# A change to a kernel

A Trainium2 kernel in raw Bass for eight cores. Each change is traced through the code before it is run; then its result is given, and at the end why.

## The inputs

From the reference program:

~~~python
D_MODEL = 1024
BATCH = 8
SEQ = 2048
DEPTH = 2
NORM_EPS = 1e-6
FFN_HALF = 0.5
D_FF = 2816
A_HEAD_DIM = 64
A_WIDTH = D_MODEL // 2
A_HEADS = A_WIDTH // A_HEAD_DIM
W_LORA = 64
A_LORA = 64
G_LORA = 128
GN_EPS = 64e-5
A_PROJ = 3 * A_WIDTH + W_LORA + A_LORA + G_LORA
A_SPLITS = (A_WIDTH, 2 * A_WIDTH, 3 * A_WIDTH, 3 * A_WIDTH + W_LORA,
            3 * A_WIDTH + W_LORA + A_LORA)
B_WIDTH = D_MODEL // 2
B_BLOCKS = 8
B_BLOCK_DIM = B_WIDTH // B_BLOCKS
CONV_WIDTH = 4
LRU_C = 8.0
IN_PROJ = A_PROJ + 2 * B_WIDTH
C_HEAD_DIM = 64
C_HEADS = D_MODEL // C_HEAD_DIM
C_WIDTH = C_HEADS * C_HEAD_DIM
Q_BLOCK = 128
def setup_inputs(seed: int = 0) -> dict:
    key = jax.random.key(seed)
    keys = iter(jax.random.split(key, 64))
    f32 = jnp.float32
    def nrm(shape, scale):
        return scale * jax.random.normal(next(keys), shape, f32)
    def gain(n):
        return 1.0 + nrm((n,), 0.05)
    def ffn_params(prefix, d):
        d[prefix + "_pre_g"] = gain(D_MODEL)
        d[prefix + "_post_g"] = gain(D_MODEL)
        d[prefix + "_w_in"] = nrm((D_MODEL, 2 * D_FF), D_MODEL ** -0.5)
        d[prefix + "_w_out"] = nrm((D_FF, D_MODEL), D_FF ** -0.5)
    d = {"x": nrm((BATCH, SEQ, D_MODEL), 1.0)}
    ffn_params("l0_ffn1", d)
    d["l0_mix_pre_g"] = gain(D_MODEL)
    d["l0_mix_post_g"] = gain(D_MODEL)
    d["l0_w_in"] = nrm((D_MODEL, IN_PROJ), D_MODEL ** -0.5)
    d["l0_mu"] = jax.random.uniform(next(keys), (A_PROJ,), f32, 0.0, 1.0)
    d["l0_w0"] = jnp.linspace(-6.0, -1.0, A_WIDTH, dtype=f32) + nrm((A_WIDTH,), 0.1)
    d["l0_w2"] = nrm((W_LORA, A_WIDTH), 0.1)
    d["l0_a0"] = nrm((A_WIDTH,), 0.1)
    d["l0_a2"] = nrm((A_LORA, A_WIDTH), A_LORA ** -0.5)
    d["l0_g2"] = nrm((G_LORA, A_WIDTH), G_LORA ** -0.5)
    d["l0_k_k"] = 0.85 + nrm((A_WIDTH,), 0.02)
    d["l0_k_a"] = 1.0 + nrm((A_WIDTH,), 0.02)
    d["l0_r_k"] = nrm((A_HEADS, A_HEAD_DIM), 0.1)
    d["l0_lnx_g"] = gain(A_WIDTH)
    d["l0_lnx_b"] = nrm((A_WIDTH,), 0.02)
    d["l0_conv_w"] = nrm((CONV_WIDTH, B_WIDTH), CONV_WIDTH ** -0.5)
    d["l0_conv_b"] = nrm((B_WIDTH,), 0.02)
    d["l0_gate_a_w"] = nrm((B_BLOCKS, B_BLOCK_DIM, B_BLOCK_DIM), B_BLOCK_DIM ** -0.5)
    d["l0_gate_a_b"] = nrm((B_WIDTH,), 0.02)
    d["l0_gate_x_w"] = nrm((B_BLOCKS, B_BLOCK_DIM, B_BLOCK_DIM), B_BLOCK_DIM ** -0.5)
    d["l0_gate_x_b"] = nrm((B_WIDTH,), 0.02)
    a_pow = jax.random.uniform(next(keys), (B_WIDTH,), f32, 0.9, 0.999) ** (1.0 / LRU_C)
    d["l0_lambda"] = jnp.log(a_pow) - jnp.log1p(-a_pow)
    d["l0_w_out"] = nrm((A_WIDTH + B_WIDTH, D_MODEL), (A_WIDTH + B_WIDTH) ** -0.5)
    ffn_params("l0_ffn2", d)
    ffn_params("l1_ffn1", d)
    d["l1_mix_pre_g"] = gain(D_MODEL)
    d["l1_mix_post_g"] = gain(D_MODEL)
    d["l1_w_qkv"] = nrm((D_MODEL, 3 * C_WIDTH), D_MODEL ** -0.5)
    d["l1_w_out"] = nrm((C_WIDTH, D_MODEL), C_WIDTH ** -0.5)
    ffn_params("l1_ffn2", d)
    return d
~~~

## The kernel

This version passes the check below. Parts that the changes do not touch are left out, as marked.

~~~python
import math
from contextlib import ExitStack
import numpy as np
import concourse.bass as bass
import concourse.mybir as mybir
from concourse.bass_utils import run_bass_kernel_spmd
F32 = mybir.dt.float32
BF16 = mybir.dt.bfloat16
AF = mybir.ActivationFunctionType
ALU = mybir.AluOpType
AX = mybir.AxisListType
SEQ = 2048
DM = 1024
DFF = 2816
NJ = 22
NORM_EPS = 1e-6
GN_EPS = 64e-5
NEG_EXP_HALF = -0.6065306597126334
N_CORES = 8
HS = (slice(0, 64), slice(64, 128))
class Sig:
    def __init__(self, name, sem, known):
        self.name, self.sem, self.known = name, sem, known
        self.n, self.at = 0, {}
    def inc(self, key, by=1):
        self.n += by
        self.at[key] = self.n
        return self.sem, by
    def __call__(self, key):
        return self.sem, (1 if self.known is None else self.known[key])
class Sigs:
    def __init__(self, nc, es, known):
        self.nc, self.es, self.known, self.all = nc, es, known, {}
    def __call__(self, name):
        if name not in self.all:
            sem = self.es.enter_context(self.nc.semaphore("s_" + name))
            self.all[name] = Sig(name, sem, None if self.known is None else self.known[name])
        return self.all[name]
class Eng:
    def __init__(self, e):
        self.e, self.past = e, {}
    def wait_ge(self, sem, value):
        if self.past.get(sem.name, 0) < value:
            self.past[sem.name] = value
            self.e.wait_ge(sem, value)
class Background:
    def __init__(self, out):
        self.out, self.q = out, []
    def add(self, chain, period=2):
        self.q.append([chain, period, period])
    def step(self, item):
        for st in item[0]:
            if st is None:
                return
            self.out.append(st)
        self.q.remove(item)
    def tick(self):
        for item in list(self.q):
            item[2] -= 1
            if item[2] <= 0:
                item[2] = item[1]
                self.step(item)
    def drain(self):
        while self.q:
            for item in list(self.q):
                self.step(item)
def ffn_order(k, ffns):
    out = []
    bg = Background(out)
    jobs = [2 * f + b for f in ffns for b in range(2)]
    def pre(ji):
        for sb in range(2):
            n = k.norm("ht", (ji, sb))
            yield ("sq", n, "x", (ji, sb))
            yield None
            yield ("stat", n)
            yield None
            yield ("std", n)
            yield None
            yield ("ht", n, ji, sb, 0)
            yield None
            yield ("ht", n, ji, sb, 1)
    def post(ji):
        for sb in range(2):
            n = k.norm("post", (("f", ji, sb), 7))
            yield ("sq", n, "y", (ji, sb))
            yield None
            yield ("stat", n)
            yield None
            yield ("std", n)
            yield None
            for d2 in range(4):
                if d2 > 0:
                    yield None
                yield ("post", n, ji, sb, d2)
# ... lines 96 to 114 left out
    return out
def up_index(ji, g, jj, sb):
    return ((ji * 2 + g) * 11 + jj) * 2 + sb
def down_index(ji, g, dc, sb):
    return ((ji * 2 + g) * 8 + dc) * 2 + sb
def act_square(k, n, src):
    if n >= 2:
        k.act.wait_ge(*k.s("stat")(n - 2))
    k.nc.scalar.activation(out=k.SQ[n % 2][:, :, :], in_=src, func=AF.Square).then_inc(*k.s("sq").inc(n))
def pe_stat(k, n):
    k.pe.wait_ge(*k.s("sq")(n))
    if n >= 2:
        k.pe.wait_ge(*k.s("std")(n - 2))
    for kc in range(8):
        mm = k.nc.tensor.matmul(k.PS[6 + n % 2][:, :], lhsT=k.ones_m[:, :], rhs=k.SQ[n % 2][:, kc, :],
                                start=(kc == 0), stop=(kc == 7))
    mm.then_inc(*k.s("stat").inc(n))
def act_std(k, n):
    k.act.wait_ge(*k.s("stat")(n))
    if n >= 2:
        k.act.wait_ge(*k.s(k.RSTD_USE[n - 2][0])(k.RSTD_USE[n - 2][1]))
    k.nc.scalar.activation(out=k.RSTD[n % 2][:, :], in_=k.PS[6 + n % 2][:, :], func=AF.Ln,
                           bias=k.eps[:, 0:1]).then_inc(*k.s("std").inc(n))
    k.act.wait_ge(*k.s("std")(n))
    k.nc.scalar.activation(out=k.RSTD[n % 2][:, :], in_=k.RSTD[n % 2][:, :], func=AF.Exp,
                           scale=-0.5).then_inc(*k.s("rstd").inc(n))
def pool_ffn(k, order):
    for st in order:
# ... lines 143 to 158 left out
def pe_ffn(k, order):
    pe, mm = k.pe, k.nc.tensor.matmul
    for st in order:
        if st[0] == "stat":
            pe_stat(k, st[1])
        elif st[0] == "up":
# ... lines 165 to 175 left out
            if i >= 2:
                pe.wait_ge(*k.s("gated")(i - 2))
            for kc in range(8):
                m = mm(k.PS[2 + i % 2][:, :], lhsT=win[:, kc, 128:256], rhs=ht[:, kc, cols],
                       start=(kc == 0), stop=(kc == 7))
            m.then_inc(*k.s("upm").inc(i))
        elif st[0] == "down":
# ... lines 183 to 186 left out
            pe.wait_ge(*k.s(f"wout{(q // 2) % 3}")(q // 2))
            pe.wait_ge(*k.s("gated")(up_index(ji, g, 10, sb)))
            if q >= 2 and ((q - 2) // 16) % 2 == 0:
                pe.wait_ge(*k.s("ycopy")(q - 2))
# ... lines 191 to 196 left out
def act_ffn(k, order):
    act, nc = k.act, k.nc
    for st in order:
# ... lines 200 to 213 left out
        elif st[0] == "up":
            i = up_index(*st[1:])
            act.wait_ge(*k.s("gate")(i))
            if i >= 2:
                act.wait_ge(*k.s("gated")(i - 2))
            nc.scalar.activation(out=k.SG[i % 2][:, :], in_=k.PS[i % 2][:, :],
                                 func=AF.Silu).then_inc(*k.s("silu").inc(i))
# ... lines 221 to 228 left out
def dve_ffn(k, order):
    dve, nc = k.dve, k.nc
    for st in order:
# ... lines 232 to 245 left out
        elif st[0] == "up":
# ... lines 247 to 253 left out
            nc.vector.tensor_tensor(out=k.ACTT[:, jj, sb * 512:(sb + 1) * 512], in0=k.SG[i % 2][:, :],
                                    in1=k.PS[2 + i % 2][:, :], op=ALU.mult).then_inc(*k.s("gated").inc(i))
        elif st[0] == "down" and st[2] == 1:
            _, ji, g, dc, sb = st
# ... lines 258 to 271 left out
def dve_post(k, n, yt, cols, tok, gi, d2, key, done, done_key):
    for dc in (2 * d2, 2 * d2 + 1):
        v = k.nc.vector.scalar_tensor_tensor(
            out=yt[:, dc, cols], in0=yt[:, dc, cols], scalar=k.gains[:, gi, dc:dc + 1],
            in1=k.RSTD[n % 2][:, :], op0=ALU.mult, op1=ALU.mult)
        v.then_inc(*k.s("post").inc((key, dc)))
    for dc in (2 * d2, 2 * d2 + 1):
        k.dve.wait_ge(*k.s("post")((key, dc)))
        v = k.nc.vector.tensor_tensor(out=k.XT[:, dc, tok:tok + 512], in0=k.XT[:, dc, tok:tok + 512],
                                      in1=yt[:, dc, cols], op=ALU.add)
    v.then_inc(*done.inc(done_key))
LRU_STEPS = ((("xb0", 0), -0.10), (("xb0", 1), -0.10), (("xb0", 2), -0.10), (("xb0", 3), -0.10),
# ... lines 284 to 303 left out
    for st, tb, c in out:
        if st in ("px", "pg", "lo"):
# ... lines 306 to 312 left out
def sp_spill(k):
    for tb in range(4):
        cols = slice(tb * 512, (tb + 1) * 512)
        for d2 in range(4):
            k.sp.wait_ge(*k.s("xadd")((tb // 2, tb % 2, d2)))
            for kc in (2 * d2, 2 * d2 + 1):
                k.nc.sync.dma_start(out=k.spill[:, kc, cols], in_=k.XT[:, kc, cols]
                                    ).then_inc(*k.s(f"spill{tb}").inc("all", 16))
def sp_lru(k):
    nc = k.nc
    nc.sync.dma_start(out=k.PL, in_=k.D["l0_pl"][:, :].rearrange("p (c n) -> p c n", c=4)).then_inc(*k.s("pl").inc(0, 16))
    nc.sync.dma_start(out=k.PH[:, :, :], in_=k.D["l0_ph"][:, :].rearrange("p (h n) -> p h n", h=4)
                      ).then_inc(*k.s("ph").inc(0, 16))
    nc.sync.dma_start(out=k.MUL[:, :], in_=k.D["l0_mul"][:, :]).then_inc(*k.s("mul").inc(0, 16))
    nc.sync.dma_start(out=k.LNG[:, :, :], in_=k.D["l0_lnx"][:, :].rearrange("p (n c) -> p n c", n=2)
                      ).then_inc(*k.s("lnx").inc(0, 16))
    nc.sync.wait_ge(*k.s("lnx")(0))
def pool_lru(k, order):
# ... lines 331 to 339 left out
    nc.gpsimd.dma_start(out=k.WA2[64:128, :], in_=k.D["l0_a2"][:, :]).then_inc(*k.s("a2").inc(0, 16))
    nc.gpsimd.dma_start(out=k.G2[:, :], in_=k.D["l0_g2"][:, :]).then_inc(*k.s("g2").inc(0, 16))
    for hs in HS:
        for dst, pat, cmp_, cm in ((k.M512, [[0, 8], [1, 64]], ALU.is_gt, 0), (k.MUS, [[0, 8], [1, 64]], ALU.is_gt, -1),
# ... lines 344 to 350 left out
    for hp in range(3):
        nc.gpsimd.dma_start(out=k.WH[hp], in_=k.D["l0_w_hp"][hp].rearrange("p (kc n) -> p kc n", kc=8)
                            ).then_inc(*k.s(f"wh{hp}").inc(0, 16))
    for st, tb, c in order:
# ... lines 355 to 371 left out
def pe_lru(k, order):
    pe, mm = k.pe, k.nc.tensor.matmul
    def to_bank(key):
        b, emptied = k.LFILL[key]
        if emptied is not None:
            pe.wait_ge(*k.s(emptied[0])(emptied[1]))
        return k.PS[b]
    for st, tb, c in order:
# ... lines 380 to 382 left out
        elif st in ("px", "pg"):
# ... lines 384 to 398 left out
        elif st == "xcb":
# ... lines 400 to 402 left out
            bank = to_bank(("ga", tb, c))
            mm(bank[:, :], lhsT=k.GAW[:, c, :], rhs=k.XCb[c], start=True, stop=True).then_inc(*k.s(f"lp{c}").inc((tb, "ga")))
            bank = to_bank(("gx", tb, c))
            mm(bank[:, :], lhsT=k.GXW[:, c, :], rhs=k.XCb[c], start=True, stop=True).then_inc(*k.s(f"lp{c}").inc((tb, "gx")))
def act_lru(k, order):
    act, f, oa, ov = k.act, k.nc.scalar.activation, k.s("oa"), k.s("ov")
    for st, tb, c in order:
        lp, la, lv, lg = (k.s(f"{x}{c % 4}") for x in ("lp", "la", "lv", "lg"))
        t = k.L[c % 4]
        bank = lambda name: k.PS[k.LFILL[(name, tb, c)][0]][:, :]
# ... lines 413 to 474 left out
    for st, tb, c in order:
# ... lines 476 to 544 left out
def dve_const(k):
# ... lines 546 to 554 left out
    v.memset(k.BLK[0:64, 0:64], 1.0)
    v.memset(k.BLK[64:128, 64:128], 1.0).then_inc(*ov.inc("blk"))
    dve.wait_ge(*ov("blk"))
    v.tensor_scalar(out=k.BLKM[:, :], in0=k.BLK[:, :], scalar1=1.0 / 64, scalar2=None, op0=ALU.mult)
    for hp in range(4):
# ... lines 560 to 562 left out
    for hp in range(4):
# ... lines 564 to 572 left out
    bg = Background(out)
    def chain(tb):
        n = k.norm("post", (("o", m, tb), 7))
        yield ("sq", n, tb)
        yield None
        yield ("stat", n)
        yield None
        yield ("std", n)
        yield None
        for d2 in range(4):
            if d2 > 0:
                yield None
            yield ("post", n, tb, d2)
    for tb in range(4):
        for dc in range(8):
# ... lines 588 to 593 left out
def pe_outproj(k, m, order):
    pe, mm = k.pe, k.nc.tensor.matmul
    for st in order:
        if st[0] == "stat":
            pe_stat(k, st[1])
        elif st[0] == "proj":
# ... lines 600 to 604 left out
            for kc in range(8):
                v = mm(k.PS[4 + i % 2][:, :], lhsT=k.WO[:, kc, dc * 128:(dc + 1) * 128],
                       rhs=k.OT[:, kc, tb * 512:(tb + 1) * 512], start=(kc == 0), stop=(kc == 7))
            v.then_inc(*k.s("oproj").inc(i))
def act_outproj(k, m, order):
    act = k.act
    for st in order:
# ... lines 612 to 617 left out
        elif st[0] == "proj":
            _, tb, dc = st
            i = (m * 4 + tb) * 8 + dc
            act.wait_ge(*k.s("oproj")(i))
            if tb >= 2:
                act.wait_ge(*k.s("oadd")((m, tb - 2, dc // 2)))
            k.nc.scalar.activation(out=k.YTO[tb % 2][:, dc, :], in_=k.PS[4 + i % 2][:, :],
                                   func=AF.Copy).then_inc(*k.s("oy").inc(i))
def dve_outproj(k, m, order):
    for st in order:
        if st[0] == "post":
            _, n, tb, d2 = st
            k.dve.wait_ge(*k.s("rstd")(n))
            if m == 0:
                k.dve.wait_ge(*k.s(f"xback{tb}")("all"))
            dve_post(k, n, k.YTO[tb % 2], slice(0, 512), tb * 512, k.GMIX[m] + 1, d2, ("o", m, tb),
                     k.s("oadd"), (m, tb, d2))
AUNITS = [(g, hp, kt) for g in range(4) for hp in range(8) for kt in range(4 * g + 3, -1, -1)]
AFIRST = {(g, hp): AUNITS.index((g, hp, 4 * g + 3)) for g in range(4) for hp in range(8)}
ALAST = {(g, hp): AUNITS.index((g, hp, 0)) for g in range(4) for hp in range(8)}
NW = 5
def mixer1_order(k):
    out = []
    bg = Background(out)
    k.ASQ_ON = {}
    def norm(what, g, use, on):
        k.AN_USE.append(use)
        n = len(k.AN_USE) - 1
        k.ASQ_ON[n] = on
        return n, [("asq", n, what, g, on), None, ("astat", n), None, ("arstd", n, g), None]
    def pre(g):
        n, steps = norm("x", g, ("aht", g), "act" if g == 0 else "pool")
        yield from steps
        for half in range(2):
            yield ("aht", n, g, half)
            yield None
        for blk in range(4):
            for tp in range(2):
                yield ("pv", g, blk, tp)
                yield None
        for hp in range(8):
            yield ("pk", g, hp)
            yield None
            yield ("pq", g, hp)
            yield None
    def post(g):
        on = "act" if g == 3 else "pool"
        for dc in range(8):
            yield ("oproj", g, dc)
            yield None
        n, steps = norm("y", g, ("apost", (g, 7)), on)
        yield from steps
        for d2 in range(4):
            yield ("apost", n, g, d2)
            yield None
    def ffn(g):
        on = "act" if g == 3 else "pool"
        n, steps = norm("x2", g, ("fht", g), on)
        yield from steps
        for half in range(2):
            yield ("fht", n, g, half)
            yield None
        for half in range(2):
            late = None
            for jj in range(11):
                for kind in ("fg", "fu"):
                    if late is not None:
                        yield (late[0] + "e",) + late[1:]
                    late = (kind, g, half, jj)
                    yield late
                    yield None
            yield (late[0] + "e",) + late[1:]
            for dc in range(8):
                yield ("fd", g, half, dc)
                yield None
        n, steps = norm("y2", g, ("fpost", (g, 7)), on)
        yield from steps
        for d2 in range(4):
            yield ("fpost", n, g, d2)
            yield None
    def window(g):
        if g > 0:
            yield from post(g - 1)
            yield from ffn(g - 1)
        if g < 3:
            yield from pre(g + 1)
    bg.add(pre(0))
    bg.drain()
    out.extend([("kv", 0, 0), ("kv", 0, 1), ("qk", 0)])
    for i in range(len(AUNITS) + 2):
        if i + 1 < len(AUNITS):
# ... lines 709 to 711 left out
            out.append(("qk", i + 1))
        if i < len(AUNITS):
            out.append(("e", i))
        if i >= 2:
            out.append(("av", i - 2))
            g, hp, kt = AUNITS[i - 2]
            if kt == 0:
                out.append(("otev", g, hp))
                if hp == 7 and g < 3:
                    bg.add(window(g + 1), 1)
                if (g, hp) != (3, 6) and (g, hp) != (3, 7):
                    g2, hp2 = (g, hp + 2) if hp < 6 else (g + 1, hp - 6)
                    if hp2 < 2 and ("pq", g2, 7) not in out:
                        bg.drain()
                    out.append(("kv", g2, hp2))
        if i == 0:
            bg.add(window(0), 1)
        bg.tick()
        if i < len(AUNITS):
            out.extend([("ln", i), ("tri", i), ("acc", i)])
            g = AUNITS[i][0]
            if g == 1 or (g == 2 and i % 2 == 0):
                bg.tick()
        if 1 <= i <= len(AUNITS):
            out.append(("att", i - 1))
    bg.drain()
    bg.add(post(3))
    bg.drain()
    bg.add(ffn(3))
    bg.drain()
    k.WAT, done = {}, []
    for st in out:
        key = weight_of(st)
        if key is not None:
            if key not in k.WAT:
                k.WAT[key] = len(k.WAT)
                done.append(None)
            done[k.WAT[key]] = st
    with_loads, of = [("ld", i, key, None) for key, i in k.WAT.items() if i < NW], list(k.WAT)
    for st in out:
        with_loads.append(st)
        key = weight_of(st)
# ... lines 754 to 756 left out
    k.ABANK, emptied = {}, {}
    free, n = [7], 0
    for st in with_loads:
# ... lines 760 to 762 left out
        if st[0] in ("pv", "pk", "pq", "oproj", "astat", "fg", "fu", "fd"):
# ... lines 764 to 771 left out
def weight_of(st):
    return {"pv": lambda: ("wv", st[1], st[2]), "pk": lambda: ("wqk", st[1], st[2]), "pq": lambda: ("wqk", st[1], st[2]),
            "oproj": lambda: ("wo", st[1], st[2]), "fg": lambda: ("win", st[1], st[2] * 11 + st[3]),
            "fu": lambda: ("win", st[1], st[2] * 11 + st[3]),
            "fd": lambda: ("wout", st[1], st[2], st[3])}.get(st[0], lambda: None)()
def aunit(i):
    g, hp, kt = AUNITS[i]
    d = kt - 4 * g
    return g, hp, kt, d, max(d, 0) * 128
def sp_mixer1(k, order):
    sp, nc = k.sp, k.nc
    for st in order:
        if st[0] == "pk":
            _, g, hp = st
            i = g * 8 + hp
            sp.wait_ge(*k.s("pkev")((g, hp)))
            nc.sync.dma_start(out=k.kdram[hp, :, g * 512:(g + 1) * 512], in_=k.KST[i % 2][:, :]
                              ).then_inc(*k.s(f"kst{i % 2}").inc(i, 16))
        elif st[0] == "pv":
            _, g, blk, tp = st
            i = (g * 4 + blk) * 2 + tp
            sp.wait_ge(*k.s("pvev")((g, blk, tp)))
            for tt in range(2):
                nc.sync.dma_start(out=k.vdram[2 * blk:2 * blk + 2, :, 4 * g + 2 * tp + tt, :].rearrange("h p c -> p h c"),
                                  in_=k.VST[i % 2][:, tt, :].rearrange("p (h c) -> p h c", h=2)
                                  ).then_inc(*k.s(f"vst{i % 2}").inc(i, 16))
        elif st[0] == "kv":
            _, g, hp = st
            slot, j = hp % 2, g * 8 + hp
            if j >= 2:
                sp.wait_ge(*k.s("av")(ALAST[((j - 2) // 8, (j - 2) % 8)]))
            sp.wait_ge(*k.s(f"kst{j % 2}")(j))
            for tp in range(2):
                i = (g * 4 + hp // 2) * 2 + tp
                sp.wait_ge(*k.s(f"vst{i % 2}")(i))
            nc.sync.dma_start(out=k.KB[slot][:, 0:(g + 1) * 512], in_=k.kdram[hp, :, 0:(g + 1) * 512]
                              ).then_inc(*k.s(f"kld{slot}").inc(j, 16))
            nc.sync.dma_start(out=k.VB[slot][:, 0:4 * g + 4, :], in_=k.vdram[hp, :, 0:4 * g + 4, :]
                              ).then_inc(*k.s(f"vld{slot}").inc(j, 16))
        elif st[0] == "fpost":
            _, _, g, d2 = st
            cols = slice(g * 512, (g + 1) * 512)
            sp.wait_ge(*k.s("fadd")((g, d2)))
            for kc in (2 * d2, 2 * d2 + 1):
                nc.sync.dma_start(out=k.outT[kc * 128:(kc + 1) * 128, cols], in_=k.XT[:, kc, cols]
                                  ).then_inc(*k.s("out").inc("all", 16))
    sp.wait_ge(*k.s("out")("all"))
def pool_mixer1(k, order):
# ... lines 820 to 823 left out
    for st in order:
# ... lines 825 to 839 left out
        elif st[0] == "asq" and st[4] == "pool":
            _, n, what, g, _ = st
            pool.wait_ge(*k.s("astat")(n - 1))
            asq_wait(k, pool, what, g)
            src = k.XT[:, :, g * 512:(g + 1) * 512] if what[0] == "x" else k.YT1[:, :, :]
            for kc in range(8):
                v = nc.gpsimd.tensor_tensor(out=k.ASQ[:, kc, :], in0=src[:, kc, :], in1=src[:, kc, :], op=ALU.mult)
            v.then_inc(*k.s("asq_pool").inc(n))
def asq_wait(k, eng, what, g):
    if what == "x2":
        eng.wait_ge(*k.s("aadd")((g, 3)))
    elif what == "y":
        eng.wait_ge(*k.s("aoprojev")((g, 7)))
    elif what == "y2":
        eng.wait_ge(*k.s("fdev")((g, 1, 7)))
def pe_mixer1(k, order):
    pe, mm = k.pe, k.nc.tensor.matmul
    for st in order:
        kind = st[0]
        if st in k.ABANK:
# ... lines 860 to 867 left out
        if kind == "astat":
            n = st[1]
            pe.wait_ge(*k.s("asq_" + k.ASQ_ON[n])(n))
            for kc in range(8):
                m = mm(bank, lhsT=k.ones_m[:, :], rhs=k.ASQ[:, kc, :], start=(kc == 0), stop=(kc == 7))
            m.then_inc(*k.s("astat").inc(n))
        elif kind == "pv":
            _, g, blk, tp = st
            pe.wait_ge(*k.s("aht")(g))
            for tt in range(2):
                tok = (2 * tp + tt) * 128
                for kc in range(8):
                    m = mm(bank[:, tt * 256:(tt + 1) * 256], lhsT=k.HTQ[:, kc, tok:tok + 128], rhs=w[:, kc, :],
                           start=(kc == 0), stop=(kc == 7))
            m.then_inc(*k.s("pv").inc(st[1:]))
        elif kind in ("pk", "pq"):
            c0 = 0 if kind == "pq" else 128
# ... lines 885 to 894 left out
        elif kind in ("fg", "fu"):
# ... lines 896 to 900 left out
        elif kind == "fd":
            _, g, half, dc = st
            wo = k.W[n % NW][:, 0:1408].rearrange("p (kc c) -> p kc c", kc=11)
            pe.wait_ge(*k.s("factt")((g, half, 10)))
            for jj in range(11):
                m = mm(bank, lhsT=wo[:, jj, :], rhs=k.ACTQ[:, jj, :], start=(jj == 0), stop=(jj == 10))
            m.then_inc(*k.s("fd").inc(st[1:]))
        elif kind == "qk":
            i = st[1]
# ... lines 910 to 954 left out
def act_mixer1(k, order):
    act, f = k.act, k.nc.scalar.activation
    for st in order:
        kind = st[0]
        if kind == "asq" and st[4] == "act":
            _, n, what, g, _ = st
            if n > 0:
                act.wait_ge(*k.s("astat")(n - 1))
            asq_wait(k, act, what, g)
            f(out=k.ASQ[:, :, :], in_=k.XT[:, :, g * 512:(g + 1) * 512] if what[0] == "x" else k.YT1[:, :, :],
              func=AF.Square).then_inc(*k.s("asq_act").inc(n))
        elif kind == "arstd":
            n = st[1]
            act.wait_ge(*k.s("astat")(n))
            if n >= 1:
                act.wait_ge(*k.s(k.AN_USE[n - 1][0])(k.AN_USE[n - 1][1]))
            f(out=k.ARSTD[:, :], in_=k.P8[:, k.ABANK[("astat", n)][0], :], func=AF.Ln,
              bias=k.eps[:, 0:1]).then_inc(*k.s("arms").inc(n))
            act.wait_ge(*k.s("arms")(n))
            f(out=k.ARSTD[:, :], in_=k.ARSTD[:, :], func=AF.Exp, scale=-0.5).then_inc(*k.s("arstd").inc(n))
        elif kind == "fge" and st[1] < 3:
            key, fe = st[1:], k.FE[:, :]
            act.wait_ge(*k.s("fgc")(key))
            if fprev(key) is not None:
                act.wait_ge(*k.s("factt")(fprev(key)))
            f(out=fe, in_=k.FG[:, :], func=AF.Exp, scale=-1.0).then_inc(*k.s("fe").inc((key, "e")))
            act.wait_ge(*k.s("fe")((key, "e")))
            f(out=fe, in_=fe, func=AF.Ln, bias=1.0).then_inc(*k.s("fe").inc((key, "l")))
            act.wait_ge(*k.s("fe")((key, "l")))
            f(out=fe, in_=fe, func=AF.Exp, scale=-1.0).then_inc(*k.s("fe").inc(key))
        elif kind == "fge":
            key, m = st[1:], (st[2] * 11 + st[3]) % 2
            act.wait_ge(*k.s("fg")(key))
            if fprev(key) is not None and fprev(fprev(key)) is not None:
                act.wait_ge(*k.s("factt")(fprev(fprev(key))))
            f(out=k.E[m][:, 0, :], in_=k.P8[:, k.ABANK[("fg",) + key][0], :], func=AF.Silu).then_inc(*k.s("fe").inc(key))
        elif kind == "e":
            i = st[1]
# ... lines 993 to 1016 left out
def fprev(key):
    i = (key[0] * 2 + key[1]) * 11 + key[2] - 1
    return None if i < 0 else (i // 22, i // 11 % 2, i % 11)
def sums_later(i):
    g, hp, kt, d, c0 = aunit(i)
    return d != 3 and kt != 0
def dve_mixer1(k, order):
    dve, v = k.dve, k.nc.vector
    v.memset(k.nones[:, :], -1.0)
    v.memset(k.zeros[:, :], 0.0).then_inc(*k.s("zb").inc(0))
    for st in order:
        kind = st[0]
        if st in k.ABANK:
            bank = k.P8[:, k.ABANK[st][0], :]
        if kind == "aht":
            _, n, g, half = st
            dve.wait_ge(*k.s("arstd")(n))
            if g == 1:
                dve.wait_ge(*k.s("pq")((0, 7)))
            elif g > 1:
                dve.wait_ge(*k.s("fu")((g - 2, 1, 10)))
            for kc in range(4 * half, 4 * half + 4):
                m = v.scalar_tensor_tensor(out=k.HTQ[:, kc, :], in0=k.XT[:, kc, g * 512:(g + 1) * 512],
                                           scalar=k.gains[:, k.GMIX[1], kc:kc + 1], in1=k.ARSTD[:, :],
                                           op0=ALU.mult, op1=ALU.mult)
            if half == 1:
                m.then_inc(*k.s("aht").inc(g))
        elif kind == "pv":
            _, g, blk, tp = st
            i = (g * 4 + blk) * 2 + tp
            dve.wait_ge(*k.s("pv")(st[1:]))
            if i >= 2:
                dve.wait_ge(*k.s(f"vst{i % 2}")(i - 2))
            v.tensor_copy(out=k.VST[i % 2][:, :, :], in_=bank.rearrange("p (a b) -> p a b", a=2)
                          ).then_inc(*k.s("pvev").inc(st[1:]))
        elif kind == "pk":
            _, g, hp = st
            i = g * 8 + hp
            dve.wait_ge(*k.s("pk")(st[1:]))
            if i >= 2:
                dve.wait_ge(*k.s(f"kst{i % 2}")(i - 2))
            v.tensor_copy(out=k.KST[i % 2][:, :], in_=bank).then_inc(*k.s("pkev").inc(st[1:]))
        elif kind == "pq":
            _, g, hp = st
            dve.wait_ge(*k.s("pq")(st[1:]))
            if g >= 2:
                dve.wait_ge(*k.s("qk")(ALAST[(g - 2, hp)]))
            v.tensor_scalar(out=k.QT[g % 2][:, hp, :], in0=bank, scalar1=0.125, scalar2=None,
                            op0=ALU.mult).then_inc(*k.s("pqev").inc(st[1:]))
        elif kind == "otev":
            _, g, hp = st
            dve.wait_ge(*k.s("av")(ALAST[(g, hp)]))
            if g >= 1:
                dve.wait_ge(*k.s("aoproj")((g - 1, 7)))
            v.tensor_copy(out=k.OTQ[:, hp, :], in_=k.P8[:, 6, :]).then_inc(*k.s("otev").inc((g, hp)))
        elif kind == "oproj":
            _, g, dc = st
            dve.wait_ge(*k.s("aoproj")(st[1:]))
            if g > 0:
                dve.wait_ge(*k.s("fadd")((g - 1, dc // 2)))
            v.tensor_copy(out=k.YT1[:, dc, :], in_=bank).then_inc(*k.s("aoprojev").inc(st[1:]))
        elif kind == "apost":
            _, n, g, d2 = st
            xt = k.XT[:, :, g * 512:(g + 1) * 512]
            dve.wait_ge(*k.s("arstd")(n))
            for dc in (2 * d2, 2 * d2 + 1):
                v.scalar_tensor_tensor(out=k.YT1[:, dc, :], in0=k.YT1[:, dc, :], scalar=k.gains[:, k.GMIX[1] + 1, dc:dc + 1],
# ... lines 1084 to 1089 left out
        elif kind == "fht":
            _, n, g, half = st
            dve.wait_ge(*k.s("arstd")(n))
            dve.wait_ge(*(k.s("pq")((g + 1, 7)) if g < 3 else k.s("fu")((2, 1, 10))))
            for kc in range(4 * half, 4 * half + 4):
                m = v.scalar_tensor_tensor(out=k.HTQ[:, kc, :], in0=k.XT[:, kc, g * 512:(g + 1) * 512],
                                           scalar=k.gains[:, k.GPRE[3], kc:kc + 1], in1=k.ARSTD[:, :],
                                           op0=ALU.mult, op1=ALU.mult)
            if half == 1:
                m.then_inc(*k.s("fht").inc(g))
        elif kind == "fge" and st[1] < 3:
            key = st[1:]
            dve.wait_ge(*k.s("fg")(key))
            if fprev(key) is not None:
                dve.wait_ge(*k.s("factt")(fprev(key)))
            v.tensor_scalar(out=k.FG[:, :], in0=k.P8[:, k.ABANK[("fg",) + key][0], :], scalar1=-40.0, scalar2=None,
                            op0=ALU.max).then_inc(*k.s("fgc").inc(key))
        elif kind == "fue":
            key, half, jj = st[1:], st[2], st[3]
            up = k.P8[:, k.ABANK[("fu",) + key][0], :]
            if st[1] < 3:
                dve.wait_ge(*k.s("fu")(key))
                dve.wait_ge(*k.s("fe")((key, "e")))
                v.tensor_tensor(out=k.FG[:, :], in0=k.FG[:, :], in1=up, op=ALU.mult).then_inc(*k.s("fm").inc(key))
                gated, other = k.FG[:, :], k.FE[:, :]
                dve.wait_ge(*k.s("fm")(key))
            else:
                gated, other = k.E[(half * 11 + jj) % 2][:, 0, :], up
                dve.wait_ge(*k.s("fu")(key))
            dve.wait_ge(*k.s("fe")(key))
            if (st[1], half) != (0, 0):
                dve.wait_ge(*k.s("fd")((st[1], 0, 7) if half == 1 else (st[1] - 1, 1, 7)))
            v.tensor_tensor(out=k.ACTQ[:, jj, :], in0=gated, in1=other, op=ALU.mult).then_inc(*k.s("factt").inc(key))
        elif kind == "fd":
            _, g, half, dc = st
            dve.wait_ge(*k.s("fd")(st[1:]))
            if half == 0:
                dve.wait_ge(*k.s("aadd")((g, dc // 2)))
                v.tensor_copy(out=k.YT1[:, dc, :], in_=bank).then_inc(*k.s("fdev").inc(st[1:]))
            else:
# ... lines 1130 to 1132 left out
        elif kind == "fpost":
            _, n, g, d2 = st
            xt = k.XT[:, :, g * 512:(g + 1) * 512]
            dve.wait_ge(*k.s("arstd")(n))
            for dc in (2 * d2, 2 * d2 + 1):
                v.scalar_tensor_tensor(out=k.YT1[:, dc, :], in0=k.YT1[:, dc, :], scalar=k.gains[:, k.GPOST[3], dc:dc + 1],
# ... lines 1139 to 1171 left out
    k.FG = t("FG", [128, 512])
    k.FE = t("FE", [128, 512])
    k.E = [t("E", [128, 2, 512]) for _ in range(2)]
# ... lines 1175 to 1184 left out
PROJ = ("r", "k", "v")
FRONT = ("sa", "pr", "pk", "pv", "kk", "cum", "nrm", "kh", "kn", "til")
MIDDLE = ("tV", "tB", "mN", "mQ", "tK", "s1", "tA", "x1", "s2", "mL", "x2", "s3", "mB", "x3", "s4", "mK", "x4", "s5",
          "r0", "x5")
BACK = ("u0", "m1", "gt", "rm", "c0", "c1", "c2", "c3", "c4", "c5", "c6", "c7", "y", "mean", "bn", "var", "t1", "out")
MASKED = {"mN": ("N", "Bt", "At", "MUS"), "mQ": ("Q", "At", "Bt", "MLS"), "mL": ("LAK", "Kt", "At", "MUS"),
          "mB": ("ARB", "Bt", "Rt", "MUI"), "mK": ("ARK", "Kt", "Rt", "MUI")}
MOVED = {"tV": ("V64", "VT"), "tB": ("B64", "Bt"), "tK": ("K64", "Kt"), "tA": ("A64", "At")}
NU = 16
LAGS = ((0.0, FRONT), (1.2, MIDDLE), (2.35, BACK))
RINGS = {"f": (0, 2), "m": (2, 3), "b": (5, 2)}
H_BANK = 7
CH = [slice(c * 64, (c + 1) * 64) for c in range(8)]
# ... lines 1198 to 1205 left out
    for st, u in out:
# ... lines 1207 to 1216 left out
    if st in ("pr", "pk", "pv"):
# ... lines 1218 to 1220 left out
    if st in MOVED:
        return [("m", MOVED[st][0], ("ra", (u, MOVED[st][0])))]
    if st in MASKED:
# ... lines 1224 to 1236 left out
def sp_rwkv(k):
    k.sp.wait_ge(*k.s("rv")((NU - 1, "Bt")))
    k.sp.wait_ge(*k.s("rg")((NU - 1, "RK")))
    sp_reload(k, (0, 1, 4, 5))
def sp_reload(k, rows):
    for tb in range(4):
        cols = slice(tb * 512, (tb + 1) * 512)
        for kc in rows:
            k.nc.sync.dma_start(out=k.XT[:, kc, cols], in_=k.spill[:, kc, cols]
                                ).then_inc(*k.s(f"xback{tb}").inc("all", 16))
def pool_rwkv(k, order):
# ... lines 1248 to 1250 left out
    F = k.F
    for st, u in order:
        hp, q = u % 4, u // 4
        X = k.X[u % 3]
# ... lines 1255 to 1304 left out
def pe_rwkv(k, order):
    pe, mm = k.pe, k.nc.tensor.matmul
    ra, rv, rg, rp = k.s("ra"), k.s("rv"), k.s("rg"), k.s("rp")
    def to_bank(u, name):
        b, emptied = k.FILL[(u, name)]
        if emptied is not None:
            pe.wait_ge(*k.s(emptied[0])(emptied[1]))
        return k.PS[b]
    def products(out, lhs, rhs):
        for c in range(8):
            for hs in HS:
                m = mm(out[hs, CH[c]], lhsT=lhs[hs, CH[c]], rhs=rhs[hs, CH[c]], start=True, stop=True)
        return m
    def gather(out, lhs, rhs, first):
        for c in range(8):
            for hs in HS:
                m = mm(out[hs, CH[c]], lhsT=lhs[hs, CH[c]], rhs=rhs[hs, CH[c]], start=first and c == 0, stop=True,
                       skip_group_check=True)
        return m
    for st, u in order:
        hp, q = u % 4, u // 4
        tok = slice(q * 512, (q + 1) * 512)
        X, M = k.X[u % 3], k.M[u % 2]
        N = k.N
        if st == "sa":
            pe.wait_ge(*k.s("w2")(0))
            pe.wait_ge(*k.s("a2")(0))
            for p in range(4):
                cols = slice(p * 128, (p + 1) * 128)
                bank = to_bank(u, f"SIG{p}")
                mm(bank[:, :], lhsT=k.WA2[0:64, cols], rhs=k.TWAL[0:64, tok], start=True,
                   stop=True).then_inc(*rp.inc((u + p, "SIG")))
                bank = to_bank(u, f"A{p}")
                mm(bank[:, :], lhsT=k.WA2[64:128, cols], rhs=k.TWAL[64:128, tok], start=True,
                   stop=True).then_inc(*rp.inc((u + p, "A")))
        elif st in ("pr", "pk", "pv"):
            which = PROJ.index(st[1])
# ... lines 1342 to 1347 left out
        elif st == "nrm":
            pe.wait_ge(*ra((u, "KK2")))
            bank = to_bank(u, "NRM")
            mm(bank[:, :], lhsT=k.BLK[:, :], rhs=k.KK2, start=True, stop=True).then_inc(*rp.inc((u, "NRM")))
        elif st in MOVED:
            dst, src = MOVED[st]
# ... lines 1354 to 1359 left out
        elif st in MASKED:
# ... lines 1361 to 1366 left out
        elif st[0] == "s":
            l = int(st[1])
            P, Q = (N["N"], N["Q"]) if l % 2 == 1 else (N["N2"], N["Q2"])
# ... lines 1370 to 1430 left out
        elif st == "mean":
            pe.wait_ge(*ra((u, "Yb")))
            bank = to_bank(u, "MEAN")
            mm(bank[:, :], lhsT=k.BLKM[:, :], rhs=k.Z["Yb"], start=True, stop=True).then_inc(*rp.inc((u, "MEAN")))
        elif st == "bn":
            pe.wait_ge(*rg((u, "RK")))
            bank = to_bank(u, "BN")
            mm(bank[:, :], lhsT=k.BLKR[:, hp, :], rhs=X["RK"], start=True, stop=True).then_inc(*rp.inc((u, "BN")))
        elif st == "var":
            pe.wait_ge(*ra((u, "Sq")))
            bank = to_bank(u, "VAR")
            mm(bank[:, :], lhsT=k.BLKM[:, :], rhs=k.Z["Sq"], start=True, stop=True).then_inc(*rp.inc((u, "VAR")))
        elif st == "out":
            pe.wait_ge(*k.s("g2")(0))
            bank = to_bank(u, "G")
            mm(bank[:, :], lhsT=k.G2[:, hp * 128:(hp + 1) * 128], rhs=k.SGL[:, tok], start=True,
               stop=True).then_inc(*rp.inc((u, "G")))
def act_rwkv(k, order):
    act, f = k.act, k.nc.scalar.activation
    ra, rv, rg, rp = k.s("ra"), k.s("rv"), k.s("rg"), k.s("rp")
    F, N, Z = k.F, k.N, k.Z
    for st, u in order:
        hp, q = u % 4, u // 4
        X, M = k.X[u % 3], k.M[u % 2]
        bank = lambda name: k.PS[k.FILL[(u, name)][0]][:, :]
# ... lines 1456 to 1464 left out
        elif st in ("pr", "pk", "pv"):
# ... lines 1466 to 1491 left out
        elif st in MOVED:
# ... lines 1493 to 1515 left out
        elif st in ("u0", "m1", "gt"):
# ... lines 1517 to 1538 left out
def dve_rwkv(k, order):
    dve, v = k.dve, k.nc.vector
    ra, rv, rg, rp = k.s("ra"), k.s("rv"), k.s("rg"), k.s("rp")
    F, N, Z = k.F, k.N, k.Z
    b3 = lambda ap: ap.rearrange("p (a b) -> p a b", a=8)
    for st, u in order:
        hp, q = u % 4, u // 4
        X, M = k.X[u % 3], k.M[u % 2]
        bank = lambda name: k.PS[k.FILL[(u, name)][0]][:, :]
        if st in ("pr", "pk", "pv"):
# ... lines 1549 to 1583 left out
        elif st in MASKED:
# ... lines 1585 to 1641 left out
GAIN_NAMES = ["l0_ffn1_pre_g", "l0_ffn1_post_g", "l0_mix_pre_g", "l0_mix_post_g", "l0_ffn2_pre_g", "l0_ffn2_post_g",
              "l1_ffn1_pre_g", "l1_ffn1_post_g", "l1_mix_pre_g", "l1_mix_post_g", "l1_ffn2_pre_g", "l1_ffn2_post_g"]
HALF_GAINS = [1, 5, 7, 11]
FFN_NAMES = ("l0_ffn1", "l0_ffn2", "l1_ffn1", "l1_ffn2")
class Kernel:
    GPRE = [0, 4, 6, 10]
    GPOST = [1, 5, 7, 11]
    GMIX = [2, 8]
    def __init__(self, es, known):
        self.nc = nc = bass.Bass("TRN2", target_bir_lowering=False)
        self.es, self.s = es, Sigs(nc, es, known)
        self.pe, self.act, self.dve = Eng(nc.tensor), Eng(nc.scalar), Eng(nc.vector)
        self.pool, self.sp = Eng(nc.gpsimd), Eng(nc.sync)
        self.n_barrier = {}
        self.RSTD_USE, self.AN_USE, self.SHARED_BANK = [], [], {}
        self.n_tiles = 0
    def norm(self, signal, key):
        self.RSTD_USE.append((signal, key))
        return len(self.RSTD_USE) - 1
    def barrier(self, eng):
        n = self.n_barrier.get(eng.e, 0)
        self.n_barrier[eng.e] = n + 1
        eng.e.drain().then_inc(self.bar, 1)
        eng.e.wait_ge(self.bar, 5 * (n + 1))
def dram(k):
    nc = k.nc
    def given(name, shape):
        return nc.dram_tensor(name, list(shape), F32, kind="ExternalInput").ap()
# ... lines 1670 to 1678 left out
    k.spill = nc.dram_tensor("xt_spill", [128, 8, SEQ], F32, kind="Internal").ap()
# ... lines 1680 to 1683 left out
    k.kdram = nc.dram_tensor("k_all", [8, 128, SEQ], BF16, kind="Internal").ap()
    k.vdram = nc.dram_tensor("v_all", [8, 128, 16, 128], BF16, kind="Internal").ap()
    k.outT = nc.dram_tensor("outT", [DM, SEQ], F32, kind="ExternalOutput").ap()
def home(k):
    nc = k.nc
    def place(es):
        def tile(name, shape, dt=F32):
            k.n_tiles += 1
            return es.enter_context(nc.sbuf_tensor(f"{name}_{k.n_tiles}", shape, dt))
        return tile
    t = place(k.es)
    k.bar = k.es.enter_context(nc.semaphore("bar"))
# ... lines 1696 to 1707 left out
    k.P8 = k.es.enter_context(nc.psum_tensor("ps", [128, 8, 512], F32))
# ... lines 1709 to 1725 left out
    def __init__(self, flat):
        self.flat, self.n = flat, 0
    def f32(self, n):
        self.n += n
        return self.flat[:, self.n - n:self.n]
    def b16(self, n):
        return self.f32(n // 2).bitcast(BF16)
    def norm(self):
        return [self.b16(4096).rearrange("p (a b) -> p a b", a=8) for _ in range(2)], [self.f32(512) for _ in range(2)]
# ... lines 1735 to 1794 left out
def norm_at(k, which):
    k.SQ, k.RSTD = k.norm_home[which]
# ... lines 1797 to 1915 left out
def build_program():
    _, known = build(None)
    nc, again = build(known)
    assert again == known
    return nc
def _col(v):
    return np.ascontiguousarray(np.asarray(v, np.float32).reshape(8, 128).T)
# ... lines 1923 to 1966 left out
_CACHE = {}
# ... lines 1968 to 1982 left out
~~~

## The check

Each version is built for the chip and then run in the instruction-level simulator with its race detector on. The run must end, and the outputs must be finite and agree with the reference within bounds. A version can fail by a data race, a semaphore race, a deadlock, NaN or inf, wrong values, a read of memory that it has not written, or a refusal by the build. The simulator fills memory that was never written with NaN and refuses most reads of bytes that still belong to an earlier tile.

## Change 1, to the kernel above

~~~diff
--- before.py
+++ after.py
@@ -644,8 +644,15 @@
         k.AN_USE.append(use)
         n = len(k.AN_USE) - 1
         k.ASQ_ON[n] = on
-        return n, [("asq", n, what, g, on), None, ("astat", n), None, ("arstd", n, g), None]
+        return n, [("asq", n, what, g, on)] + [None] * (6 if on == "pool" else 1) + [("astat", n), None, ("arstd", n, g), None]
+    def fill(st, tight):
+        yield st
+        yield None
+        yield (st[0] + "e",) + st[1:]
+        if not tight:
+            yield None
     def pre(g):
+        tight = g < 2
         n, steps = norm("x", g, ("aht", g), "act" if g == 0 else "pool")
         yield from steps
         for half in range(2):
@@ -653,43 +660,36 @@
             yield None
         for blk in range(4):
             for tp in range(2):
-                yield ("pv", g, blk, tp)
-                yield None
+                yield from fill(("pv", g, blk, tp), tight)
         for hp in range(8):
-            yield ("pk", g, hp)
-            yield None
-            yield ("pq", g, hp)
-            yield None
+            yield from fill(("pk", g, hp), tight)
+            yield from fill(("pq", g, hp), tight)
     def post(g):
         on = "act" if g == 3 else "pool"
         for dc in range(8):
-            yield ("oproj", g, dc)
-            yield None
+            yield from fill(("oproj", g, dc), True)
         n, steps = norm("y", g, ("apost", (g, 7)), on)
         yield from steps
         for d2 in range(4):
             yield ("apost", n, g, d2)
             yield None
     def ffn(g):
-        on = "act" if g == 3 else "pool"
+        on, tight = "act" if g == 3 else "pool", g in (0, 3)
         n, steps = norm("x2", g, ("fht", g), on)
         yield from steps
         for half in range(2):
             yield ("fht", n, g, half)
             yield None
         for half in range(2):
-            late = None
             for jj in range(11):
-                for kind in ("fg", "fu"):
-                    if late is not None:
-                        yield (late[0] + "e",) + late[1:]
-                    late = (kind, g, half, jj)
-                    yield late
-                    yield None
-            yield (late[0] + "e",) + late[1:]
+                yield from fill(("fg", g, half, jj), tight)
+                if jj > 0:
+                    yield ("gated", g, half, jj - 1)
+                yield ("sig", g, half, jj)
+                yield from fill(("fu", g, half, jj), tight)
+            yield ("gated", g, half, 10)
             for dc in range(8):
-                yield ("fd", g, half, dc)
-                yield None
+                yield from fill(("fd", g, half, dc), tight)
         n, steps = norm("y2", g, ("fpost", (g, 7)), on)
         yield from steps
         for d2 in range(4):
@@ -721,7 +721,7 @@
                     bg.add(window(g + 1), 1)
                 if (g, hp) != (3, 6) and (g, hp) != (3, 7):
                     g2, hp2 = (g, hp + 2) if hp < 6 else (g + 1, hp - 6)
-                    if hp2 < 2 and ("pq", g2, 7) not in out:
+                    if hp2 < 2 and ("pqe", g2, 7) not in out:
                         bg.drain()
                     out.append(("kv", g2, hp2))
         if i == 0:
@@ -729,9 +729,7 @@
         bg.tick()
         if i < len(AUNITS):
             out.extend([("ln", i), ("tri", i), ("acc", i)])
-            g = AUNITS[i][0]
-            if g == 1 or (g == 2 and i % 2 == 0):
-                bg.tick()
+            bg.tick()
         if 1 <= i <= len(AUNITS):
             out.append(("att", i - 1))
     bg.drain()
@@ -781,13 +779,13 @@
 def sp_mixer1(k, order):
     sp, nc = k.sp, k.nc
     for st in order:
-        if st[0] == "pk":
+        if st[0] == "pke":
             _, g, hp = st
             i = g * 8 + hp
             sp.wait_ge(*k.s("pkev")((g, hp)))
             nc.sync.dma_start(out=k.kdram[hp, :, g * 512:(g + 1) * 512], in_=k.KST[i % 2][:, :]
                               ).then_inc(*k.s(f"kst{i % 2}").inc(i, 16))
-        elif st[0] == "pv":
+        elif st[0] == "pve":
             _, g, blk, tp = st
             i = (g * 4 + blk) * 2 + tp
             sp.wait_ge(*k.s("pvev")((g, blk, tp)))
@@ -972,7 +970,7 @@
               bias=k.eps[:, 0:1]).then_inc(*k.s("arms").inc(n))
             act.wait_ge(*k.s("arms")(n))
             f(out=k.ARSTD[:, :], in_=k.ARSTD[:, :], func=AF.Exp, scale=-0.5).then_inc(*k.s("arstd").inc(n))
-        elif kind == "fge" and st[1] < 3:
+        elif kind == "sig" and st[1] < 3:
             key, fe = st[1:], k.FE[:, :]
             act.wait_ge(*k.s("fgc")(key))
             if fprev(key) is not None:
@@ -982,7 +980,7 @@
             f(out=fe, in_=fe, func=AF.Ln, bias=1.0).then_inc(*k.s("fe").inc((key, "l")))
             act.wait_ge(*k.s("fe")((key, "l")))
             f(out=fe, in_=fe, func=AF.Exp, scale=-1.0).then_inc(*k.s("fe").inc(key))
-        elif kind == "fge":
+        elif kind == "fge" and st[1] == 3:
             key, m = st[1:], (st[2] * 11 + st[3]) % 2
             act.wait_ge(*k.s("fg")(key))
             if fprev(key) is not None and fprev(fprev(key)) is not None:
@@ -1026,8 +1024,8 @@
     v.memset(k.zeros[:, :], 0.0).then_inc(*k.s("zb").inc(0))
     for st in order:
         kind = st[0]
-        if st in k.ABANK:
-            bank = k.P8[:, k.ABANK[st][0], :]
+        if (kind[:-1],) + st[1:] in k.ABANK:
+            bank = k.P8[:, k.ABANK[(kind[:-1],) + st[1:]][0], :]
         if kind == "aht":
             _, n, g, half = st
             dve.wait_ge(*k.s("arstd")(n))
@@ -1041,7 +1039,7 @@
                                            op0=ALU.mult, op1=ALU.mult)
             if half == 1:
                 m.then_inc(*k.s("aht").inc(g))
-        elif kind == "pv":
+        elif kind == "pve":
             _, g, blk, tp = st
             i = (g * 4 + blk) * 2 + tp
             dve.wait_ge(*k.s("pv")(st[1:]))
@@ -1049,14 +1047,14 @@
                 dve.wait_ge(*k.s(f"vst{i % 2}")(i - 2))
             v.tensor_copy(out=k.VST[i % 2][:, :, :], in_=bank.rearrange("p (a b) -> p a b", a=2)
                           ).then_inc(*k.s("pvev").inc(st[1:]))
-        elif kind == "pk":
+        elif kind == "pke":
             _, g, hp = st
             i = g * 8 + hp
             dve.wait_ge(*k.s("pk")(st[1:]))
             if i >= 2:
                 dve.wait_ge(*k.s(f"kst{i % 2}")(i - 2))
             v.tensor_copy(out=k.KST[i % 2][:, :], in_=bank).then_inc(*k.s("pkev").inc(st[1:]))
-        elif kind == "pq":
+        elif kind == "pqe":
             _, g, hp = st
             dve.wait_ge(*k.s("pq")(st[1:]))
             if g >= 2:
@@ -1069,7 +1067,7 @@
             if g >= 1:
                 dve.wait_ge(*k.s("aoproj")((g - 1, 7)))
             v.tensor_copy(out=k.OTQ[:, hp, :], in_=k.P8[:, 6, :]).then_inc(*k.s("otev").inc((g, hp)))
-        elif kind == "oproj":
+        elif kind == "oproje":
             _, g, dc = st
             dve.wait_ge(*k.s("aoproj")(st[1:]))
             if g > 0:
@@ -1102,25 +1100,26 @@
             dve.wait_ge(*k.s("fg")(key))
             if fprev(key) is not None:
                 dve.wait_ge(*k.s("factt")(fprev(key)))
-            v.tensor_scalar(out=k.FG[:, :], in0=k.P8[:, k.ABANK[("fg",) + key][0], :], scalar1=-40.0, scalar2=None,
+            v.tensor_scalar(out=k.FG[:, :], in0=bank, scalar1=-40.0, scalar2=None,
                             op0=ALU.max).then_inc(*k.s("fgc").inc(key))
-        elif kind == "fue":
+        elif kind == "fue" and st[1] < 3:
+            key = st[1:]
+            dve.wait_ge(*k.s("fu")(key))
+            dve.wait_ge(*k.s("fe")((key, "e")))
+            v.tensor_tensor(out=k.FG[:, :], in0=k.FG[:, :], in1=bank, op=ALU.mult).then_inc(*k.s("fm").inc(key))
+        elif kind == "gated":
             key, half, jj = st[1:], st[2], st[3]
-            up = k.P8[:, k.ABANK[("fu",) + key][0], :]
+            dve.wait_ge(*k.s("fe")(key))
             if st[1] < 3:
+                dve.wait_ge(*k.s("fm")(key))
+                gated, other = k.FG[:, :], k.FE[:, :]
+            else:
                 dve.wait_ge(*k.s("fu")(key))
-                dve.wait_ge(*k.s("fe")((key, "e")))
-                v.tensor_tensor(out=k.FG[:, :], in0=k.FG[:, :], in1=up, op=ALU.mult).then_inc(*k.s("fm").inc(key))
-                gated, other = k.FG[:, :], k.FE[:, :]
-                dve.wait_ge(*k.s("fm")(key))
-            else:
-                gated, other = k.E[(half * 11 + jj) % 2][:, 0, :], up
-                dve.wait_ge(*k.s("fu")(key))
-            dve.wait_ge(*k.s("fe")(key))
+                gated, other = k.E[(half * 11 + jj) % 2][:, 0, :], k.P8[:, k.ABANK[("fu",) + key][0], :]
             if (st[1], half) != (0, 0):
                 dve.wait_ge(*k.s("fd")((st[1], 0, 7) if half == 1 else (st[1] - 1, 1, 7)))
             v.tensor_tensor(out=k.ACTQ[:, jj, :], in0=gated, in1=other, op=ALU.mult).then_inc(*k.s("factt").inc(key))
-        elif kind == "fd":
+        elif kind == "fde":
             _, g, half, dc = st
             dve.wait_ge(*k.s("fd")(st[1:]))
             if half == 0:
~~~

### Trace

1. The hunks, in order.
   - `norm` in `mixer1_order`: more `None` gaps between `asq` and `astat` when `on` is "pool". A new `fill` yields a bank fill, a gap, then the same step with an "e" suffix, and a further gap unless `tight`. It touches step order only.
   - `pre`: `pv`, `pk` and `pq` go through `fill`.
   - `post` and `ffn`: `oproj`, `fg`, `fu` and `fd` go through `fill`. New steps `sig` and `gated` appear, and `gated` of tile jj-1 comes after the `fg` fill of tile jj.
   - The `kv` guard looks for `"pqe"`. `bg.tick()` runs twice per unit for every g.
   - `sp_mixer1`: stores are triggered at `pke` and `pve`; semaphores `kst*` and `vst*` are unchanged.
   - `act_mixer1`: the sigmoid chain moves from `fge` to `sig` for g < 3 (buffers FG, FE; semaphores `fgc`, `fe`, `factt`). For g == 3 Silu stays at `fge`.
   - `dve_mixer1`: `bank` is looked up under `kind[:-1]`; evacuations move to `pve`, `pke`, `pqe`, `oproje`, `fde`. `fge` reads `bank`. `fue` is split into `fue` (FG times up, semaphore `fm`) and `gated` (ACTQ, semaphore `factt`).

2. `norm` gaps. `None` only ends a background step in `Background.step`. The relative order `asq`, `astat`, `arstd` stays. ASQ is still guarded by `pool.wait_ge(*k.s("astat")(n - 1))`, and PE by `k.s("asq_" + k.ASQ_ON[n])(n)`. Closed.

3. Bank lookup. For `("pve", 0, 0, 0)`, `kind[:-1]` gives "pv", so the key is `("pv", 0, 0, 0)`, the tuple PE fills under. For `("fge", 0, 0, 0)` it gives the `fg` key, and for `("fue", ...)` the `fu` key. Could another kind strip to a real key by accident? "fd" gives "f", "aht" gives "ah", "qk" gives "q"; none is an allocated kind. The `fge` read from `bank` therefore equals the old `k.P8[:, k.ABANK[("fg",) + key][0], :]`. Closed.

4. `pre(0)`, drained first. The order is pv(0,0,0), pve, pv(0,0,1), pve, and so on to pq(0,7), pqe. DVE at `pve` waits on `k.s("pv")`, copies bank to `VST[i % 2]`, and increments `pvev`. At i = 2 it waits on `vst0` for i = 0, which SP raises at `pve` of i = 0, earlier in SP's list. The last, pk i = 7, waits on `kst1` for i = 5, likewise earlier. Lines 764 to 771 and 860 to 867 (which bank is given and how PE waits for emptying) are left out; nothing is claimed about them. No cycle appears among the printed waits.

5. `kv` loads. SP at `("kv", 0, 0)` waits on `kst0` for j = 0 and on `vst0`, `vst1` for i = 0 and 1, all issued from `pke`/`pve` steps already in `out`. For a later group the drain condition `("pqe", g2, 7) not in out` matches the new last step of `pre`, and every `pke`/`pve` of the group precedes it. Closed.

6. `post(0)`. `oproj` then `oproje`: DVE waits on `aoproj`, copies into YT1 and increments `aoprojev`. `asq_wait` for "y" needs `aoprojev((0, 7))`, which comes before the `asq` step. The `apost` steps follow. Nothing here waits on a later step.

7. `ffn(0)`, first half, expanded by hand. For jj = 0 the `fg` fill yields fg0, None, fge0; there is no `gated`; then sig0; then fu0, None, fue0. For jj = 1 the `fg` fill yields fg1, None, fge1; only after that fill does `if jj > 0: yield ("gated", g, half, jj - 1)` run and yield gated0; then sig1, fu1, None, fue1. DVE's own list is thus fge0, fue0, fge1, gated0, fue1, fge2, gated1, and so on, with other DVE work between.

8. jj = 0. fge0 waits on `fg`; `fprev((0, 0, 0))` computes i = -1 and returns None, so there is no `factt` wait. DVE writes FG and raises `fgc` to 1. ACT at sig0 waits on `fgc`, then runs Exp, Ln, Exp into FE with a wait on `fe` between each pair. DVE at fue0 waits on `fu` and on `fe((key, "e"))`, which ACT raises after its first Exp; sig0 precedes fu0, so this is reachable. DVE multiplies FG by the bank in place and raises `fm`. All is met.

9. jj = 1. Is FG, a single buffer, safe when fge1 overwrites it before gated0 has read it? The context lines kept in the `fge` branch answer:
   `if fprev(key) is not None:`
   `dve.wait_ge(*k.s("factt")(fprev(key)))`.
   For key (0, 0, 1), i = 0, so `fprev` is (0, 0, 0) and the wait is on `factt` reaching the value recorded for (0, 0, 0), which is 1. So no overwrite is possible, but who raises that value?

10. The only printed increment of `factt` is in the new `gated` branch: `v.tensor_tensor(out=k.ACTQ[:, jj, :], ...).then_inc(*k.s("factt").inc(key))`. It is a DVE instruction, and for key (0, 0, 0) it sits after fge1 in DVE's list (step 7). The `bg` queue runs one window's generator in order, and `gated` is yielded strictly after `fge` of the next tile; interleaved attention steps cannot move it ahead.

11. Could the wait be skipped or met otherwise? `Eng.wait_ge` skips only where `self.past` already holds a value at least as high. fge1 is DVE's first wait on `factt`, so past is 0 and 1 is emitted. `Sig.__call__` gives the known value 1 in the second build, and 1 in the first. No other engine increments `factt` in the printed lines. The wait sits in the Vector engine's own instruction stream, and the Trainium skill page on the Vector engine's scalar operands (DVE: scalar operands, raw-bit mode, write accounting and state) calls the DVE's queue one in-order queue; so gated0 cannot pass fge1.

12. In the kernel before, the tile's multiply into ACTQ was in `fue`, and `fue` of tile 0 came before `fge` of tile 1, so the same wait was satisfied. The change moved the increment past the wait. The cycle holds whatever the timing: DVE stalls at fge1 of ffn(0). ACT stalls at sig1 on `fgc((0, 0, 1))`, and PE then stalls on bank emptying or on scores.

13. Remaining places. For g == 3, DVE's `fge` branch is limited to `st[1] < 3`, so the wait is absent there. ACT's `fge` waits on the tile two back: at jj = 2 it needs `factt` of tile 0, and gated0 is queued after fg1 on DVE, whose list has no later obstacle. The E buffers alternate, so that part stands. ACT's sig1 waits on `factt` of tile 0 too, and gated0 precedes sig1 in the list; that would be fine if DVE reached gated0. `gated` for g = 3 reads the `fu` bank; its emptying signal is in left-out lines.

14. Would something fail before ffn(0)? The changes met earlier (steps 2 to 6) show no unwritten read, no unordered access and no illegal operand: the operations on each engine are the same kinds as before. The first certain fault is therefore the self-wait of DVE at `("fge", 0, 0, 1)`, where `factt` must be 1 while its increment is queued behind. The forecast is a deadlock.

Verdict before the run: it deadlocks (chance of passing: 2 in 100).

### Result

The version deadlocked.

~~~text
DeadlockException: Deadlock detected!
simulate(): machine quiescent with 5 timeline(s) still parked — deadlock:
  Core 0: DVE waits for an instruction of its own.
  Core 0: DVE is stuck at I-4001 (EventSemaphore, just before kernel.py:1103): s_factt (Sem176) is 0 and must be >= 1. DVE I-4005 (TensorTensor, kernel.py:1121) would add 1, but comes 4 instructions after this wait, on the same engine; 87 more instructions would add to it.
  Core 0: PE is stuck at I-33382 (EventSemaphore, just before kernel.py:897): s_fgc (Sem172) is 1 and must be >= 2. DVE I-4002 (TensorScalarPtr, kernel.py:1103) would add 1, but comes 1 instruction after I-4001, where DVE is stuck; 64 more instructions would add to it.
  Core 0: SP is stuck at I-40225 (EventSemaphore, just after kernel.py:807): s_av (Sem164) is 48 and must be >= 56. PE I-33400 (Matmult, kernel.py:950) would add 1, but comes 18 instructions after I-33382, where PE is stuck; 271 more instructions would add to it.
  Core 0: ACT is stuck at I-10959 (EventSemaphore, just before kernel.py:978): s_fgc (Sem172) is 1 and must be >= 2. DVE I-4002 (TensorScalarPtr, kernel.py:1103) would add 1, but comes 1 instruction after I-4001, where DVE is stuck; 64 more instructions would add to it.
  Core 0: PL is stuck at I-7471 (EventSemaphore, just before kernel.py:836): s_fu (Sem173) is 1 and must be >= 2. PE I-33390 (Matmult, kernel.py:897) would add 1, but comes 8 instructions after I-33382, where PE is stuck; 86 more instructions would add to it.
~~~

## Trying a fix

Steps 9 and 10 found it: I-4001 is the `factt` >= 1 wait at `("fge", 0, 0, 1)`, and I-4005 is `gated` of tile 0, queued behind it. The repair must list `gated` of jj-1 before `fge` of jj; placing it after the `fg` gap keeps it late.

~~~diff
--- before.py
+++ after.py
@@ -683,7 +683,11 @@
         for half in range(2):
             for jj in range(11):
-                yield from fill(("fg", g, half, jj), tight)
+                yield ("fg", g, half, jj)
+                yield None
                 if jj > 0:
                     yield ("gated", g, half, jj - 1)
+                yield ("fge", g, half, jj)
+                if not tight:
+                    yield None
                 yield ("sig", g, half, jj)
                 yield from fill(("fu", g, half, jj), tight)
~~~

DVE now lists `fue` and `gated` of tile jj-1 before `fge` of tile jj, so each `factt` wait follows its increment; `gated` needs `fe` and `fm`, raised by earlier steps. All guards on FG, FE and ACTQ stay, and no signal count changes. For g == 3 the `fu` bank is held past the next `fg` fill, which is safe whatever the number of banks, since DVE does not wait for that fill. The left-out bank lines are the remaining risk, a small one. Chance of passing: 90 in 100.

The patched version passed the check.

The run confirms that the patch cures the cycle; the patched version was not run on a chip. It adds no order beyond what the single FG buffer needs: for g < 3 the `fge` wait on `factt` already demanded it. Given up is only the listing of `gated` after the next `fge`; it still follows the next `fg` fill and its gap. No other printed place needs mending, as tile 10's `gated` already precedes the next half's `fge`. That holding the `fu` bank for g == 3 is safe "whatever the number of banks" was more than the printed code shows, since the lines that choose a bank are left out; the pass shows it only for the banks that this kernel gives.

## Why change 1 failed

On an in-order queue a wait can be met by the same engine only if the increment stands before it. The rule comes from program order and from the DVE's single queue, which the trace names. Before the change the multiply into ACTQ sat in `fue`, listed before the next tile's `fge`.

A chip would hang too (not run): the Trainium skill's page on debugging hangs lists unsatisfiable semaphore waits as a cause.

The trace in hindsight. Steps 9 to 11 decided it, and they hold. One overstatement, in step 10: "`gated` is yielded strictly after `fge` of the next tile" holds for tiles 0 to 9 of a half; tile 10's `gated` comes after the jj loop, before the next half's first `fge`. This does not touch tile 0.

Step 14's claim that nothing fails earlier rested partly on left-out bank lines. The first run reached the second tile of ffn(0), and the patched version passed, which settles it for the check. Step 13's doubt about the emptying of the `fu` bank for g = 3 was not reached by the first run; the patched version, which keeps that read in `gated`, settles that for the check as well.

To carry over. When a semaphore's increment moves into a new pipeline step on an in-order engine, write out that engine's instruction list for two consecutive tiles and check that the increment comes before every wait in the same queue that needs it.
